# A change to a kernel

A Trainium2 kernel in raw Bass. Each change is traced through the code before it is run; then its result is given, and at the end why.

## The inputs

From the reference program:

~~~python
D_MODEL = 2048
BATCH = 1
SEQ = 512
DEPTH = 1
HEAD_DIM = D_MODEL // 16
N_HEADS_MOBA = 6
N_HEADS_FOX = 6
N_HEADS_MEM = 4
W_MOBA = N_HEADS_MOBA * HEAD_DIM
W_FOX = N_HEADS_FOX * HEAD_DIM
W_MEM = N_HEADS_MEM * HEAD_DIM
MIX_WIDTH = W_MOBA + W_FOX + W_MEM
IN_WIDTH = 4 * W_MOBA + 4 * W_FOX + N_HEADS_FOX + 2 * W_MEM
N_MEM = 256
MOBA_BLOCK = 256
MOBA_TOPK = 3
MOBA_Q_CHUNK = 16
FOX_Q_BLOCK = 128
T5_BUCKETS = 32
T5_MAX_DIST = 128
EPS = 1e-6
NEG = -1e30
kernel_name = "hybrid_moba_fox_memory_parallel_heads"
_drawn_inputs = setup_inputs
def setup_inputs(seed: int = 0) -> dict:
    key = jax.random.key(seed)
    ks = jax.random.split(key, 11)
    f32 = jnp.float32
    x = jax.random.normal(ks[0], (BATCH, SEQ, D_MODEL), f32)
    mem = jax.random.normal(ks[1], (BATCH, N_MEM, D_MODEL), f32)
    w_in = jax.random.normal(ks[2], (DEPTH, D_MODEL, IN_WIDTH), f32) * D_MODEL ** -0.5
    b_forget = 2.0 + 0.5 * jax.random.normal(ks[3], (DEPTH, N_HEADS_FOX), f32)
    w_mem_kv = jax.random.normal(ks[4], (DEPTH, D_MODEL, 2 * W_MEM), f32) * D_MODEL ** -0.5
    w_out = jax.random.normal(ks[5], (DEPTH, MIX_WIDTH, D_MODEL), f32) * MIX_WIDTH ** -0.5
    g_pre = 1.0 + 0.1 * jax.random.normal(ks[6], (DEPTH, D_MODEL), f32)
    g_post = 1.0 + 0.1 * jax.random.normal(ks[7], (DEPTH, D_MODEL), f32)
    g_mem = 1.0 + 0.1 * jax.random.normal(ks[8], (DEPTH, D_MODEL), f32)
    rel_bias = 0.5 * jax.random.normal(ks[9], (N_HEADS_MOBA, T5_BUCKETS), f32)
    return {"x": x, "mem": mem, "w_in": w_in, "b_forget": b_forget, "w_mem_kv": w_mem_kv,
            "w_out": w_out, "g_pre": g_pre, "g_post": g_post, "g_mem": g_mem,
            "rel_bias": rel_bias}
def setup_inputs(seed=0):
    import zlib
    import numpy as np
    out = dict(_drawn_inputs(seed))
    spreads = {}
    factors = {'g_mem': 2.897}
    for name, (base, spread) in spreads.items():
        noise = np.random.default_rng([zlib.crc32(name.encode()), seed]).standard_normal(out[name].shape)
        drawn = base * np.exp(spread * noise) if base else spread * noise
        out[name] = jnp.asarray(drawn.astype(out[name].dtype))
    for name, factor in factors.items():
        out[name] = (out[name] * factor).astype(out[name].dtype)
    return out
~~~

## The kernel

This version passes the check below. Parts that the changes do not touch are left out, as marked.

~~~python
import math
from contextlib import ExitStack
import numpy as np
import concourse.bass as bass
from concourse import mybir
F32 = mybir.dt.float32
F32R = mybir.dt.float32r
BF16 = mybir.dt.bfloat16
ALU = mybir.AluOpType
ACTF = mybir.ActivationFunctionType
AX_X = mybir.AxisListType.X
P = 128
D = 2048
S = 512
T2 = S // 2
KT = D // P
KH = KT // 2
QB = S // P
NMEM = 256
MB = NMEM // P
DH = 128
NA, NB, NM = 6, 6, 4
# ... lines 23 to 50 left out
TOK_A, TOK_B, TOK_C, TOK_D, TOK_E, TOK_F, TOK_G = range(7)
R11, R21, R22, R12 = range(4)
WHOLE = {TOK_A: 0, TOK_D: 1, TOK_F: 2}
LATE = {TOK_B: 0, TOK_C: 1, TOK_E: 2, TOK_G: 3}
# ... lines 55 to 76 left out
def operand(p, i):
    return MEM_PIECES + PRODUCTS * p + i
# ... lines 79 to 109 left out
class ABHead:
    def __init__(self, a):
        self.a, self.hh, self.scores, self.pt, self.y_tile = a, NM + a, 2 * NM + 4 * a, 2 * NM + 3 * a, a
        self.memory, self.v = False, NM + a
        self.forgetting = a >= NA
        self.pair_q = NM + 2 * a
        self.pair_g = self.pair_q + 1
def head_before(p):
# ... lines 118 to 120 left out
    if second:
        return ABHead(a)
    return ABHead(a - 1) if a else MHead(NM - 1)
# ... lines 124 to 129 left out
def build(nc, x, mem, w_in, b_forget, w_mem_kv, w_out, g_pre, g_post, g_mem, rel_bias, buckets, out):
    ctx = ExitStack()
    with ctx:
        base = [(nc.sbuf_base + 31) // 32 * 32]
        def place(name, shape, dt, at=None):
            off = base[0] if at is None else at
            t = nc.alloc_sbuf_tensor_at(name, shape, dt, offset=off)
            if at is None:
# ... lines 138 to 145 stand in the diff
        q, q_at = place("q", [P, 2, S], F32R)
        gate, gate_at = place("gate", [P, S], F32)
        ybuf, _ = place("ybuf", [P, S], F32)
        prob, prob_at = place("prob", [P, 2, S], F32)
        pT, pT_at = place("pT", [P, 2, QB, S], F32R)
        kv, kv_at = place("kv", [P, 4 * S], F32R)
# ... lines 152 to 160 stand in the diff
        eps, _ = place("eps", [P, 1], F32)
        gains, _ = place("gains", [P, 2, KT], F32)
        gains_neg, _ = place("gains_neg", [P, KT], F32)
        relT, _ = place("relT", [BUCKETS + 1, NA], F32)
        bfor, _ = place("bfor", [NB, 1], F32)
        wf_raw, _ = place("wf_raw", [P, KT, NB], F32)
        wf_sum, _ = place("wf_sum", [P, KH, NB], F32)
        sq, _ = place("sq", [P, 8], F32)
        part, _ = place("part", [P, QB, OCH], F32)
        stat, _ = place("stat", [P, 6, 8], F32)
        negmax, _ = place("negmax", [P, QB], F32)
        rowmax, _ = place("rowmax", [P, QB], F32)
        rowsum, _ = place("rowsum", [P, QB], F32)
        rinv, _ = place("rinv", [P, QB], F32)
        stage, _ = place("stage", [P, 4, D], F32, at=ws_at)
        memT, _ = place("memT", [P, 2, KT, NMEM], F32R, at=tok_hi_at)
        tok_f32, _ = place("tok_f32", [P, 4, KH, T2], F32, at=tok_lo_at)
        pT_mem, _ = place("pT_mem", [P, 2, MB, S], F32R, at=pT_at)
        kmv, kmv_at = place("kmv", [P, 4 * NM, NMEM], F32R, at=pT_at + 4 * 2 * MB * S)
        waste, _ = place("waste", [P, D], BF16, at=kmv_at + 4 * 8 * NMEM)
        waste_mem, _ = place("waste_mem", [P, D], BF16, at=kmv_at + 4 * 12 * NMEM)
        rstd_mem, _ = place("rstd_mem", [P, NMEM], F32, at=sm_at)
        rstd_diag, _ = place("rstd_diag", [P, MB, P], F32, at=sm_at + 4 * NMEM)
        k_mem, _ = place("k_mem", [P, NMEM], F32, at=bias_low_at)
        gain_rows, _ = place("gain_rows", [KT, 2, P], F32, at=bias_low_at + 4 * NMEM)
        ones, _ = place("ones", [P, P], F32, at=bias_low_at + 4 * 2 * NMEM)
        wf, _ = place("wf", [P, 4, KH, 38], F32R, at=pT_at)
        hot, _ = place("hot", [BUCKETS + 1, TABLE], F32, at=tok_at + 4 * 2 * 2 * KH * T2)
        table, _ = place("table", [NA, TABLE], F32, at=prob_at)
        fbuf, _ = place("fbuf", [NB, 4, S], F32, at=sm_at)
        whole_f32, _ = place("whole_f32", [P, 3, 2, KH, T2], F32, at=tok_at)
        more_ring, _ = place("more_ring", [P, 2, 2, PW], F32R, at=ws_at)
        out_five, _ = place("out_five", [P, 2, S], F32, at=kv_at + 4 * 2 * S)
        out_six, _ = place("out_six", [P, 2, S], F32, at=vT_at)
        waste_o, _ = place("waste_o", [P, S], BF16, at=sm_at + 4 * PW)
        gpost, _ = place("gpost", [P, D], F32, at=gate_at)
        o_sb = [place("o_sb0", [P, QB, 2, S], F32, at=pT_at)[0], place("o_sb1", [P, QB, 2, S], F32, at=tok_at)[0]]
        xres = [place(f"xres{s}", [P, D], F32, at=at)[0]
                for s, at in enumerate([tok_lo_at + 4 * D, tok_hi_at + 4 * D, tok_lo_at, tok_hi_at])]
        def token_operand(i):
# ... lines 201 to 206 stand in the diff
            return ctx.enter_context(nc.psum_tensor(name, [P, S], F32))
        d_ps = [pb("d_ps0"), pb("d_ps1")]
        c_ps = pb("c_ps")
        e_ps = pb("e_ps")
# ... lines 211 to 213 left out
        mem_ps = tile_ps + [c_ps, e_ps, d_ps[1], tile_ps[0]]
        v_mem_ps = [c_ps, e_ps]
        table_banks = [(c_ps, 0, S), (e_ps, S, TABLE)]
        f_ps = pt_ps[0]
        out_d = [d_ps, pt_ps]
        out_c = score_ps
        out_e = [c_ps, e_ps]
# ... lines 221 to 224 left out
        sum_dram = {(g, i): nc.dram_tensor(f"sum_dram{g}{i}", [KH * P, S], F32).ap()
                    for g in range(OUT_GROUPS) for i in SUM_OF}
        y_dram_v = y_dram.rearrange("(e p) s -> p e s", p=P)
        def sem(name):
            return ctx.enter_context(nc.semaphore(name))
# ... lines 230 to 252 left out
        used = sem("used")
# ... lines 254 to 281 left out
        f_exp = sem("f_exp")
        f_den = sem("f_den")
        f_series = sem("f_series")
        f_pool = sem("f_pool")
        f_parts = sem("f_parts")
        f_scan = sem("f_scan")
# ... lines 288 to 300 stand in the diff
        gate_tanh = sem("gate_tanh")
        gate_ready = sem("gate_ready")
        scores_done = sem("scores_done")
        max_done = sem("max_done")
# ... lines 305 to 336 left out
            return raw[:, m % RAW]
        def sum_tile(p, s):
            return sums[:, (4 * p + s) % SUMS]
        def first_taken(engine, p, half):
# ... lines 341 to 347 stand in the diff
            if p < NM:
                engine.wait_ge(gate_ready, 2 * p + 2)
            elif (p - NM) % 2:
                engine.wait_ge(gate_ready, 2 * (NM + (p - NM) // 2) + 2)
            else:
                engine.wait_ge(k_ready, 2 * ((p - NM) // 2) + 2)
# ... lines 354 to 356 left out
        def w_out_block(g, n, k):
            return w_out[0, KH * P * k:KH * P * (k + 1), S * (2 * g + n):S * (2 * g + n + 1)]
# ... lines 359 to 362 left out
        results = [(g, i, 2 * (i in (TOK_E, TOK_F)) + b, 2 * g + (i in (TOK_E, TOK_G)))
                   for g, i in OUT_PRODUCTS if i in (TOK_D, TOK_E, TOK_F, TOK_G) for b in range(2)]
        def result_count(g, i, b):
            return [r[:2] for r in results].index((g, i)) + b + 1
        def product_done(engine, g, i, b):
            if b == 0:
                engine.wait_ge(half_done, OUT_PRODUCTS.index((g, i)) + 1)
            else:
                engine.wait_ge(used, product_end(g, i))
        def result_bank(g, i, b):
            return {TOK_D: out_c, TOK_F: out_e, TOK_G: out_d[g]}[i][b]
# ... lines 374 to 378 left out
        def _(sp):
# ... lines 380 to 388 left out
            def load_memory(half):
                cols = slice(D // 2 * half, D // 2 * (half + 1))
                sp.dma_start(stage[:, 1, cols], token_tile(1)[:, cols]).then_inc(mem_landed[1][half], 16)
            def load(m, src):
# ... lines 393 to 395 left out
                elif before >= MEM_PIECES:
                    p, j = divmod(before - MEM_PIECES, 4)
                    if j == R22:
                        sp.wait_ge(lo_done, operand(p, TOK_G) + 1)
# ... lines 400 to 471 left out
            def load_y(i):
                k, t = Y_PART[i]
                sp.wait_ge(used, operand(last_pair, i) + 1)
# ... lines 475 to 492 left out
            sp.wait_ge(used, product_end(1, TOK_B))
# ... lines 494 to 496 left out
            sp.wait_ge(used, product_end(1, TOK_C))
# ... lines 498 to 507 left out
        def _(pe):
            def three(dst, lhs, rhs, start, stop):
                pe.matmul(dst, lhs[0], rhs[0], start=start, stop=False, skip_group_check=True)
                pe.matmul(dst, lhs[1], rhs[0], start=False, stop=False, skip_group_check=True)
                return pe.matmul(dst, lhs[0], rhs[1], start=False, stop=stop, skip_group_check=True)
            def weights(n):
                return ring[:, n % RING].rearrange("p h (k m) -> p h k m", m=P)
            def strip(t, between):
                if t >= 2:
                    pe.wait_ge(mem_free, t - 1)
                for half in range(2):
                    pe.wait_ge(lo_done, 2 * t + half + 1)
                    w = weights(2 * t + half)
                    for k in range(KH):
                        kt = KH * half + k
                        if t == 0 and k % 2 == 0:
                            pe.wait_ge(bank_taken, kt // 2 + 1)
                        last = three(d_ps[t % 2][:, 0:NMEM], (w[:, 0, k], w[:, 1, k]), (memT[:, 0, kt], memT[:, 1, kt]),
                                     kt == 0, kt == KT - 1)
                    last.then_inc(used, 1)
                    if half == 0:
                        between()
            def product(p, i):
                bank = {TOK_B: e_ps, TOK_F: e_ps, TOK_D: c_ps}.get(i, d_ps[p % 2])
                if i == TOK_A and p >= 2:
                    second_taken(pe, p - 2)
                if i == TOK_B and p == 0:
                    pe.wait_ge(v_ready, NM)
                if i == TOK_B and p >= 1:
                    first_taken(pe, p - 1, 1)
# ... lines 538 to 545 stand in the diff
                if p == 0 and i in LATE:
# ... lines 547 to 556 stand in the diff
                    n = 8 * pair + b
                    if b % 4 == 0:
                        for i in range(2):
                            if pair == 0:
                                pe.wait_ge(mem_landed[i][half], 16)
# ... lines 562 to 573 left out
            def turn_v_mem(m):
                pe.wait_ge(mem_free, NM + m + 1)
                if m > 1:
                    pe.wait_ge(v_ready, m - 1)
                for b in range(MB):
# ... lines 579 to 585 stand in the diff
                    pe.wait_ge(pt_ready, head.pt)
                for b in range(QB):
                    last = pe.transpose(pt_ps[1][:, P * b:P * (b + 1)], vT[:, P * b:P * (b + 1)], ident[:])
                last.then_inc(v_turned, 1)
            def scores(head, blocks):
# ... lines 591 to 593 left out
                elif blocks[0] == 0:
                    pe.wait_ge(q_ready, 2 * (head.hh + 1))
                    pe.wait_ge(k_ready, 2 * (head.a + 1))
                    pe.wait_ge(pt_ready, head.pt)
                for qb in blocks:
                    qs = (q[:, 0, P * qb:P * (qb + 1)], q[:, 1, P * qb:P * (qb + 1)])
                    if head.memory:
                        dst = score_ps[qb // 2][:, NMEM * (qb % 2):NMEM * (qb % 2 + 1)]
                        last = three(dst, qs, (kmv[:, 2 * head.m], kmv[:, 2 * head.m + 1]), True, True)
                        if qb % 2:
                            last.then_inc(scores_done, 1)
                    else:
                        n = P * (qb + 1)
                        last = three(score_ps[qb % 2][:, 0:n], qs, (kv[:, 0:n], kv[:, S:S + n]), True, True)
# ... lines 608 to 627 left out
            def prob_times_v(head):
                pe.wait_ge(pt_ready, head.pt + (2 if head.memory else 3))
                pe.wait_ge(v_ready, head.v + 1)
                bank = pt_ps[0]
                nb = MB if head.memory else QB
                for hl_v, hl_p in ((0, 0), (1, 0), (0, 1)):
                    for kb in range(nb):
# ... lines 635 to 639 left out
                        last = pe.matmul(bank[:, first:S], v, pT[:, hl_p, kb, first:S] if not head.memory else
                                         pT_mem[:, hl_p, kb, first:S],
                                         start=(hl_v, hl_p, kb) == (0, 0, 0), stop=(hl_p == 1 and kb == nb - 1),
                                         skip_group_check=True)
# ... lines 644 to 662 left out
            def spread_rstd():
                pe.wait_ge(diag_ready, MB)
                pe.matmul(c_ps[:, 0:NMEM], ones[:], rstd_diag[:], start=True, stop=True).then_inc(rstd_spread, 1)
# ... lines 666 to 681 left out
            def forget_gates(which, i, cols, first=False, final=False):
                halves = token_operand(i)
                for k in range(KH):
                    for h in range(2):
                        last = pe.matmul(f_ps[0:38, cols], wf[:, which, k], halves[h][:, k], start=first and k + h == 0,
                                         stop=final and k == KH - 1 and h == 1, skip_group_check=True)
                return last
            forget_gates(0, TOK_A, slice(0, T2), first=True)
            forget_gates(1, TOK_D, slice(0, T2))
# ... lines 691 to 697 stand in the diff
                    return
                if head.memory:
                    if i == 0:
                        scores(head, range(QB))
                    if i == 4:
# ... lines 703 to 706 left out
                elif p == head.pair_g:
# ... lines 708 to 721 left out
            for p in range(PAIRS):
                for i in range(PRODUCTS):
                    product(p, i)
                    if p == 0 and i == TOK_D:
                        pe.wait_ge(late_ready, LATE_ORDER.index(TOK_E) + 1)
                        forget_gates(2, TOK_E, slice(T2, S), final=True).then_inc(f_done, 1)
                    attention(p, i)
            def out_passes(g, i, j, b, bank):
                w = out_slot((g, i, j)).rearrange("p h (e n) -> p h e n", e=2)
                hi, lo = token_operand(i)
                cols = slice(P * b, P * (b + 1))
# ... lines 733 to 737 left out
            def before_block(g, i, b):
# ... lines 739 to 748 left out
                if i == TOK_B and g == 1:
                    pe.wait_ge(o_gained, result_count(0, TOK_F, b))
# ... lines 751 to 758 left out
            for n, (g, i, j) in enumerate(STEPS):
                bank = {TOK_D: out_c, TOK_B: out_e, TOK_F: out_e}.get(i, out_d[g])
# ... lines 761 to 770 left out
                if n == 1:
                    for b in range(2):
                        before_block(g, i, b)
                        for k in range(2):
# ... lines 775 to 777 left out
                            if b == 1:
                                last.then_inc(used, 1)
# ... lines 780 to 792 left out
                last.then_inc(used, 1)
# ... lines 794 to 812 left out
        def _(act):
            def hi(n, dst, src):
                act.activation(dst, src, ACTF.Copy).then_inc(hi_done, 1)
            def hi_mem(n):
                act.wait_ge(raw_landed[n % RAW], 16 * (n // RAW + 1))
                if n >= RING:
                    act.wait_ge(used, n - RING + 1)
                hi(n, ring[:, n % RING, 0], raw_tile(n))
            def hi_operand(p, i):
# ... lines 822 to 829 left out
                act.wait_ge(used, n - RING + 1)
                hi(n, ring[:, n % RING, 0], src)
            def hi_out(step):
# ... lines 833 to 837 left out
                if at < RING:
                    act.wait_ge(used, n - RING + 1)
                elif at < OUT_RING:
                    act.wait_ge(lo_done, operand(last_pair, TOK_F) + 1)
                else:
                    act.wait_ge(used, n - OUT_RING + 1)
# ... lines 844 to 854 left out
            def hi_memory(b0, b1):
                for b in range(b0, b1):
                    act.wait_ge(bank_turned, b + 1)
                    for j in range(2):
                        kt = 2 * b + j
                        last = act.activation(memT[:, 0, kt], turn_ps(0, b)[:, T2 * j:T2 * (j + 1)],
                                              ACTF.Copy, scale=gains[:, 0, kt:kt + 1])
                    last.then_inc(bank_hi, 1)
            def take_tokens(pair, half):
                for b in range(4 * half, 4 * half + 4):
                    act.wait_ge(bank_turned, 8 * pair + b + 1)
                    for j in range(2):
                        kt = 2 * b + j
                        k = kt % KH
                        src = turn_ps(pair, b)[:, T2 * j:T2 * (j + 1)]
                        g, g_neg = gains[:, 1, kt:kt + 1], gains_neg[:, kt:kt + 1]
                        if (pair, half) == (1, 0):
                            act.activation(tok[:, WHOLE[TOK_A], 0, k], src, ACTF.Copy, scale=g_neg)
                            last = act.activation(token_f32(TOK_B)[:, k], src, ACTF.Copy, scale=g)
                        elif (pair, half) == (1, 1):
                            act.activation(tok[:, WHOLE[TOK_D], 0, k], src, ACTF.Copy, scale=g)
                            last = act.activation(token_f32(TOK_G)[:, k], src, ACTF.Copy, scale=g)
                        elif (pair, half) == (2, 0):
                            last = act.activation(token_f32(TOK_E)[:, k], src, ACTF.Copy, scale=g)
                        else:
                            last = act.activation(tok[:, WHOLE[TOK_F], 0, k], src, ACTF.Copy, scale=g)
                    last.then_inc(bank_hi, 1)
            def hi_late(i):
                if i == TOK_B:
                    act.wait_ge(used, MEM_PIECES)
                    act.wait_ge(bank_taken, TURNS)
                if i == TOK_G:
# ... lines 887 to 918 stand in the diff
            def second_strip(p, i):
                late = i == TOK_E
                cols = slice(T2, S) if late else slice(0, T2)
                if late:
# ... lines 923 to 929 stand in the diff
                        act.wait_ge(scores_done, ABHead((p - NM) // 2).scores)
                    act.activation(kv[:, cols], src, ACTF.Copy).then_inc(k_hi, 1)
                    return
                head = MHead(p) if p < NM else ABHead((p - NM) // 2)
                if late and head.hh > 0:
                    act.wait_ge(y_raw, head.hh)
                act.activation(gate[:, cols], src, ACTF.Tanh, scale=0.5).then_inc(gate_tanh, 1)
            def hi_v(count, dst, src):
                act.wait_ge(v_turned, count + 1)
                act.activation(dst, src, ACTF.Copy).then_inc(v_hi, 1)
            def hi_v_mem(m):
                hi_v(m, kmv[:, 2 * NM + 2 * m], v_mem_ps[m % 2][:, 0:NMEM])
            def exps(head, i):
                act.wait_ge(negmax_ready, head.scores + i + 1)
                if head.memory:
# ... lines 945 to 948 left out
                    for qb in (2 * i, 2 * i + 1):
                        cols = slice(NMEM * (qb % 2), NMEM * (qb % 2 + 1))
                        last = act.activation(prob[:, i, cols], score_ps[i][:, cols], ACTF.Exp,
                                              bias=negmax[:, qb:qb + 1], accum_out=rowsum[:, qb:qb + 1])
                else:
                    n = P * (i + 1)
                    last = act.activation(prob[:, i % 2, 0:n], prob[:, i % 2, 0:n], ACTF.Exp, scale=-1.0,
                                          bias=negmax[:, i:i + 1], accum_out=rowsum[:, i:i + 1])
                last.then_inc(exp_done, 1)
            def normalise(head, pair):
                act.wait_ge(rinv_ready, 2 * head.hh + pair + 1)
                for qb in (2 * pair, 2 * pair + 1):
# ... lines 961 to 964 left out
                    act.activation(part_, part_, ACTF.Copy, scale=rinv[:, qb:qb + 1]).then_inc(prob_ready, 1)
# ... lines 966 to 972 left out
            for half in range(2):
                cols = slice(D // 2 * half, D // 2 * (half + 1))
                act.dma_start(stage[:, 0, cols], token_tile(0)[:, cols]).then_inc(mem_landed[0][half], 16)
# ... lines 976 to 983 left out
            for t in range(STRIPS_MEM):
# ... lines 985 to 992 left out
                if 1 <= t <= NM:
                    act.wait_ge(mem_free, t)
                    act.activation(kmv[:, 2 * (t - 1)], k_mem[:], ACTF.Copy).then_inc(k_hi, 1)
                if t == NM + 1:
                    for i, (bank, lo_, hi_) in enumerate(table_banks):
                        act.wait_ge(table_made, i + 1)
                        act.activation(table[:, lo_:hi_], bank[0:NA, 0:hi_ - lo_], ACTF.Copy).then_inc(table_copied, 1)
# ... lines 1000 to 1015 left out
                if t == 5:
                    act.wait_ge(forget_landed, 32)
                    act.wait_ge(wf_cleared, 2)
                    act.activation(wf[:, 0, :, 0:NB], wf_raw[:, 0:KH], ACTF.Copy, scale=-1.0)
                    act.activation(wf[:, 1, :, 0:NB], wf_raw[:, KH:KT], ACTF.Copy)
                    act.activation(wf[:, 2, :, 0:NB], wf_raw[:, 0:KH], ACTF.Copy)
                    act.activation(wf[:, 3, :, 0:NB], wf_sum[:], ACTF.Copy).then_inc(wf_hi, 1)
            hi_late(TOK_B)
            hi_v_mem(2)
            hi_operand(0, 2)
            hi_v_mem(3)
# ... lines 1027 to 1032 stand in the diff
                    second_strip(p, TOK_G)
            def after_operand(p, i):
                if i == TOK_E and p >= NM:
                    second_strip(p, TOK_E)
                if p == 0 and i == TOK_A:
                    hi_late(TOK_E)
                if p == 0 and i == TOK_B:
                    hi_late(TOK_G)
                if p == 0 and i == TOK_E:
                    act.wait_ge(f_done, 1)
                    act.activation(fbuf[:, 1], f_ps[32:32 + NB, :], ACTF.Copy).then_inc(f_low, 1)
                if p == 0 and i == TOK_G:
                    act.wait_ge(f_neg, 1)
                    act.activation(fbuf[:, 1], fbuf[:, 2], ACTF.Exp).then_inc(f_exp, 1)
# ... lines 1047 to 1057 left out
                elif head is not None and p == head.pair_g:
# ... lines 1059 to 1085 left out
            for p in range(PAIRS):
                for i in range(PRODUCTS):
# ... lines 1088 to 1093 left out
                    if p == last_pair and i == TOK_E:
                        act.wait_ge(y_landed[TOK_A], 16)
                        hi_y(TOK_A)
                    after_operand(p, i)
            def square(g, i, b):
# ... lines 1099 to 1111 left out
                act.activation(waste_o[:], src, ACTF.Square, accum_out=part[:, s, n:n + 1]).then_inc(part_done, 1)
            def out_taken(g, i):
                if i == TOK_A:
                    if g == 0:
                        act.wait_ge(bank_marked, 2)
                    else:
                        act.wait_ge(o_gained, result_count(g - 1, TOK_D, 1))
                    for b in range(2):
                        product_done(act, g, i, b)
                        act.activation(out_c[b][:], out_d[g][b][:], ACTF.Copy, scale=-1.0).then_inc(out_seeded, 1)
                if i == TOK_B:
# ... lines 1123 to 1126 left out
                    for b in range(2):
                        product_done(act, g, i, b)
                        act.activation(out_five[:, b], out_e[b][:], ACTF.Copy, scale=-1.0).then_inc(out_five_taken, 1)
                if i == TOK_C:
                    if g > 0:
                        act.wait_ge(out_less_six, 2 * g)
                    for b in range(2):
                        product_done(act, g, i, b)
                        act.activation(out_six[:, b], out_d[g][b][:], ACTF.Copy).then_inc(out_six_taken, 1)
# ... lines 1136 to 1138 left out
            def y_work(n):
                if n == 0:
                    hi_v(last_head.v, kv[:, 2 * S:3 * S], pt_ps[1][:])
                    act.wait_ge(y_landed[TOK_D], 32)
# ... lines 1143 to 1181 left out
        def _(dve):
# ... lines 1183 to 1192 left out
            def add_weights(p, i):
# ... lines 1194 to 1200 left out
                if before >= 0:
                    dve.wait_ge(lo_done, operand(before // 4, SUM_USER[before % 4]) + 1)
# ... lines 1203 to 1212 left out
                dve.tensor_tensor(sum_tile(p, s), one, two, ALU.add).then_inc(sum_done, 1)
# ... lines 1214 to 1251 left out
            def take_tokens(pair, half):
                for b in range(4 * half, 4 * half + 4):
                    dve.wait_ge(bank_hi, 8 * pair + b + 1)
                    for j in range(2):
                        kt = 2 * b + j
                        k = kt % KH
                        src = turn_ps(pair, b)[:, T2 * j:T2 * (j + 1)]
# ... lines 1259 to 1261 left out
                        if (pair, half) != (2, 0):
                            i, by = {(1, 0): (TOK_A, g_neg), (1, 1): (TOK_D, g), (2, 1): (TOK_F, g)}[(pair, half)]
                            last = scaled(tok[:, WHOLE[i], 1, k], by, tok[:, WHOLE[i], 0, k].bitcast(F32), ALU.subtract)
                        if (pair, half) == (2, 0):
                            last = scaled(token_f32(TOK_B)[:, k], g_neg, token_f32(TOK_B)[:, k], ALU.add)
                        if (pair, half) == (2, 1):
                            scaled(token_f32(TOK_C)[:, k], g, token_f32(TOK_B)[:, k], ALU.add)
                            last = scaled(token_f32(TOK_E)[:, k], g_neg, token_f32(TOK_E)[:, k], ALU.add)
                    last.then_inc(bank_taken, 1)
            def lo_late(i):
                dve.wait_ge(late_hi, LATE_ORDER.index(i) + 1)
                minus(tok_lo[:, LATE[i]], token_f32(i), tok_hi[:, LATE[i]]).then_inc(late_ready, 1)
            def gated(head):
                dve.wait_ge(pv_done, head.hh + 1)
                dve.wait_ge(gate_ready, 2 * (head.hh + 1))
                if head.hh > 0:
                    dve.wait_ge(y_stored, 16 * head.hh)
                bank = pt_ps[0]
                dve.scalar_tensor_tensor(out=ybuf[:], in0=bank[:], scalar=0.5, in1=gate[:], op0=ALU.mult,
                                         op1=ALU.mult).then_inc(y_raw, 1)
            def take_product(p, i):
# ... lines 1283 to 1292 stand in the diff
                head = MHead(p) if p < NM else ABHead((p - NM) // 2)
                half, bank = (0, c_ps) if i == TOK_D else (1, e_ps)
                cols = slice(T2 * half, T2 * (half + 1))
                dve.wait_ge(q_hi, 2 * head.hh + half + 1)
                dve.scalar_tensor_tensor(out=q[:, 1, cols], in0=bank[:, 0:T2], scalar=SCALE, in1=q[:, 0, cols].bitcast(F32),
                                         op0=ALU.mult, op1=ALU.subtract).then_inc(q_ready, 1)
            def second_strip(p, i):
                late = i == TOK_E
                cols = slice(T2, S) if late else slice(0, T2)
                low_cols = slice(S + cols.start, S + cols.stop)
                src = last_two[:] if late else d_ps[p % 2][:, 0:T2]
                if p >= NM and (p - NM) % 2 == 0:
                    head = ABHead((p - NM) // 2)
                    count = 2 * head.a + (1 if late else 2)
                    dve.wait_ge(k_hi, NM + count)
                    minus(kv[:, low_cols], src, kv[:, cols]).then_inc(k_ready, 1)
                    return
                head = MHead(p) if p < NM else ABHead((p - NM) // 2)
                count = 2 * head.hh + (1 if late else 2)
                dve.wait_ge(gate_tanh, count)
                dve.scalar_tensor_tensor(out=gate[:, cols], in0=gate[:, cols], scalar=1.0, in1=src, op0=ALU.add,
                                         op1=ALU.mult).then_inc(gate_ready, 1)
            def copy_v_mem(t):
                dve.wait_ge(used, 2 * t + 2)
                if t > NM:
                    dve.wait_ge(v_turned, t - NM)
                dve.tensor_tensor(vT[:, 0:NMEM], d_ps[t % 2][:, 0:NMEM], rstd_mem[:], ALU.mult).then_inc(mem_free, 1)
# ... lines 1320 to 1357 left out
            dve.tensor_copy(gains[:].rearrange("p g k -> p (g k)"), d_ps[0][:, 0:2 * KT]).then_inc(gain_copied, 1)
# ... lines 1359 to 1371 left out
            for t in range(STRIPS_MEM):
# ... lines 1373 to 1377 left out
                if 1 <= t <= NM:
                    dve.wait_ge(used, 2 * t)
# ... lines 1380 to 1408 left out
                if t == 4:
                    dve.wait_ge(forget_landed, 32)
                    dve.tensor_tensor(wf_sum[:], wf_raw[:, 0:KH], wf_raw[:, KH:KT], ALU.add).then_inc(wf_cleared, 1)
# ... lines 1412 to 1424 left out
            dve.tensor_tensor(token_f32(TOK_G), token_f32(TOK_G), token_f32(TOK_C), ALU.subtract).then_inc(late_f32, 1)
            lo_v_mem(3)
            lo_late(TOK_C)
            def forget_series(n):
# ... lines 1429 to 1435 left out
                elif n == 1:
                    dve.tensor_tensor(s2, e, e, ALU.mult).then_inc(f_series, 1)
                elif n == 2:
                    dve.tensor_scalar(p, s2, SERIES[0], None, ALU.mult).then_inc(f_series, 1)
                elif n < last - 1:
                    dve.scalar_tensor_tensor(out=p, in0=p, scalar=SERIES[n - 2], in1=s2, op0=ALU.add, op1=ALU.mult
                                             ).then_inc(f_series, 1)
                elif n == last - 1:
                    dve.scalar_tensor_tensor(out=p, in0=p, scalar=1.0, in1=e, op0=ALU.add, op1=ALU.mult
                                             ).then_inc(f_series, 1)
                else:
                    dve.wait_ge(f_pool, 4)
                    dve.tensor_tensor(z, p, z, ALU.subtract).then_inc(f_parts, 1)
            def before_operand(p, i):
# ... lines 1450 to 1455 stand in the diff
                    if i == 6:
                        invert(head, 1)
            def after_operand(p, i):
                if i == TOK_C:
                    take_product(p, i)
                if i in (TOK_D, TOK_F):
# ... lines 1462 to 1464 left out
                if p == 0 and i == TOK_B:
# ... lines 1466 to 1468 left out
                if p == 0 and i == TOK_E:
                    dve.wait_ge(f_low, 1)
                    dve.scalar_tensor_tensor(out=fbuf[:, 0], in0=f_ps[0:NB, :], scalar=bfor[:, 0:1], in1=fbuf[:, 1],
                                             op0=ALU.add, op1=ALU.add).then_inc(f_z, 1)
# ... lines 1473 to 1477 left out
                if p == NM - 1 and i == TOK_G:
                    dve.wait_ge(f_parts, 1)
                    dve.tensor_tensor_scan(fbuf[:, 1], fbuf[:, 3], fbuf[:, 0], 0.0, ALU.add, ALU.add).then_inc(f_scan, 1)
# ... lines 1481 to 1493 left out
                elif head is not None and p == head.pair_g:
# ... lines 1495 to 1497 left out
                    if i == 4:
                        row_max(head, 2)
                        row_max(head, 3)
                        if p == last_pair:
                            lo_y(TOK_A, 1).then_inc(y_ready, 1)
# ... lines 1503 to 1515 left out
            def lo_y(i, count, e0=0, e1=KH):
                dve.wait_ge(y_split, count)
                hi, lo = token_operand(i)
                whole, low, high = token_f32(i)[:, e0:e1], lo[:, e0:e1], hi[:, e0:e1]
# ... lines 1520 to 1525 left out
            def last_gated():
                dve.wait_ge(pv_done, NH)
                dve.wait_ge(gate_ready, 2 * NH)
                dve.wait_ge(used, OPERANDS)
# ... lines 1530 to 1533 left out
            def y_work(n):
                if n == 0:
                    lo_v(last_head.v, kv[:, 3 * S:4 * S], pt_ps[1][:], kv[:, 2 * S:3 * S])
                    lo_y(TOK_D, 3, 0, LAST_TILE)
                    lo_y(TOK_D, 3, LAST_TILE + 1, KH).then_inc(y_ready, 1)
                if n in (1, 2):
                    lo_pt(last_head, n)
                if n == 4:
                    last_gated()
                    lo_y(TOK_D, 4, LAST_TILE, LAST_TILE + 1).then_inc(y_ready, 1)
                if n == 6:
                    dve.wait_ge(y_landed[TOK_B], 16)
                    dve.wait_ge(y_landed[TOK_E], 16)
                    add_y(TOK_B, TOK_B, TOK_E, ALU.subtract)
                if n == 8:
                    dve.wait_ge(y_landed[TOK_F], 32)
# ... lines 1550 to 1552 left out
                if n == 9:
                    dve.wait_ge(y_sum, 2)
                    lo_y(TOK_B, 5).then_inc(y_ready, 1)
# ... lines 1556 to 1567 left out
                if n == 19:
                    lo_y(TOK_F, 9).then_inc(y_ready, 1)
# ... lines 1570 to 1601 left out
            def finish(m, s, meanwhile):
                dve.wait_ge(part_done, max(n for n, r in enumerate(results) if r[2] == s) + 1)
                dve.tensor_reduce(sq[:, s:s + 1], part[:, s], AX_X, ALU.add).then_inc(ssq_done, 1)
# ... lines 1605 to 1607 left out
                for j in range(OCH):
                    o = result_tile(s, j)
                    dve.wait_ge(o_gained, [r[2:] for r in results].index((s, j)) + 1)
                    dve.scalar_tensor_tensor(out=o, in0=o, scalar=stat[:, 4, s:s + 1], in1=xres[s][:, S * j:S * (j + 1)],
                                             op0=ALU.mult, op1=ALU.add).then_inc(final_done, 1)
# ... lines 1613 to 1631 left out
        def _(pool):
# ... lines 1633 to 1652 left out
            pool.tensor_tensor(s2, s2, z, ALU.subtract).then_inc(f_neg, 1)
            chain(pool.tensor_scalar(z, z, 0.0, None, ALU.min))
            pool.wait_ge(f_exp, 1)
            pool.tensor_scalar(p, e, 2.0, None, ALU.add).then_inc(f_den, 1)
            def add_term(g, i):
                pool.wait_ge(sum_copied[g, i], 16)
                for j in range(SUBS):
                    pool.dma_start(rows_of(sum_dram[g, i], j), rows_of(w_out_block(g, *DRAM_SUM[i][1]), j),
                                   accum_op=ALU.add).then_inc(sum_added[g, i], 16)
            for u in ADDED_EARLY:
                add_term(*u)
            for a in range(NA, NAB):
                pool.wait_ge(bias_landed, 16 * (a + 1))
                pool.tensor_tensor(bias[:, S - P:S], bias[:, S - P:S], mask[:], ALU.add).then_inc(bias_masked, 1)
# ... lines 1667 to 1691 left out
~~~

## The check

Each version is built for the chip and then run in the instruction-level simulator with its race detector on. The run must end, and the outputs must be finite and agree with the reference within bounds. A version can fail by a data race, a semaphore race, a deadlock, NaN or inf, wrong values, a read of memory that it has not written, or a refusal by the build. The simulator fills memory that was never written with NaN and refuses most reads of bytes that still belong to an earlier tile.

## Change 1, to the kernel above

~~~diff
--- before.py
+++ after.py
@@ -138,8 +138,8 @@
                 base[0] = off + (4 * int(np.prod(shape[1:])) + 31) // 32 * 32
             return t, off
         tok, tok_at = place("tok", [P, 3, 2, KH, T2], F32R)
-        tok_lo, tok_lo_at = place("tok_lo", [P, 4, KH, T2], F32R)
-        tok_hi, tok_hi_at = place("tok_hi", [P, 4, KH, T2], F32R)
+        late, tok_hi_at = place("late", [P, 2, 4, KH, T2], F32R)
+        tok_hi, tok_lo, tok_lo_at = late[:, 0], late[:, 1], tok_hi_at + 4 * 4 * KH * T2
         raw, raw_at = place("raw", [P, RAW, PW], F32)
         ring, ring_at = place("ring", [P, RING, 2, PW], F32R)
         sums, ws_at = place("sums", [P, SUMS, PW], F32)
@@ -152,9 +152,8 @@
         bias, sm_at = place("bias", [P, S], F32)
         bias_low, bias_low_at = place("bias_low", [P, 6 * P], F32)
         vT, vT_at = place("vT", [P, S], F32)
-        _, spare_at = place("spare", [P, T2], F32)
-        one_six, _ = place("one_six", [P, T2], F32)
-        five, _ = place("five", [P, T2], F32)
+        five, _ = place("five", [P, 2, T2], F32)
+        one_six, _ = place("one_six", [P, 2, T2], F32)
         last_two, _ = place("last_two", [P, T2], F32)
         ident, _ = place("ident", [P, P], F32)
         mask, _ = place("mask", [P, P], F32)
@@ -201,6 +200,10 @@
             if i in WHOLE:
                 return tok[:, WHOLE[i], 0], tok[:, WHOLE[i], 1]
             return tok_hi[:, LATE[i]], tok_lo[:, LATE[i]]
+        def halves(bank):
+            return bank[:].rearrange("p (h t) -> p h t", h=2)
+        def both_parts(i):
+            return tok[:, WHOLE[i]] if i in WHOLE else late[:, :, LATE[i]]
         def token_f32(i):
             return tok_f32[:, LATE[i]] if i in LATE else whole_f32[:, WHOLE[i], 1]
         def pb(name):
@@ -288,13 +291,15 @@
         c_seeded = sem("c_seeded")
         five_taken = sem("five_taken")
         six_taken = sem("six_taken")
+        low_taken = sem("low_taken")
+        merged = sem("merged")
+        five_added = sem("five_added")
         e_less_six = sem("e_less_six")
         last_two_ready = sem("last_two_ready")
         q_hi = sem("q_hi")
         q_ready = sem("q_ready")
         k_hi = sem("k_hi")
         k_ready = sem("k_ready")
-        v_copied = sem("v_copied")
         v_turned = sem("v_turned")
         v_hi = sem("v_hi")
         v_ready = sem("v_ready")
@@ -341,7 +346,7 @@
             if p < NM:
                 engine.wait_ge(q_ready, 2 * p + half + 1)
             elif (p - NM) % 2:
-                engine.wait_ge(v_copied, 2 * ((p - NM) // 2) + half + 1)
+                engine.wait_ge(merged, 3 * p + half + 1)
             else:
                 engine.wait_ge(q_ready, 2 * (NM + (p - NM) // 2) + half + 1)
         def second_taken(engine, p):
@@ -538,8 +543,6 @@
                 if i == TOK_C:
                     pe.wait_ge(c_seeded, p + 1)
                 if i == TOK_E:
-                    pe.wait_ge(six_taken, p + 1)
-                if i == TOK_F:
                     pe.wait_ge(e_less_six, p + 1)
                 if i == TOK_G:
                     pe.wait_ge(last_two_ready, p + 1)
@@ -547,10 +550,12 @@
                     pe.wait_ge(late_ready, LATE_ORDER.index(i) + 1)
                 pe.wait_ge(lo_done, operand(p, i) + 1)
                 w = weights(operand(p, i))
-                hi, lo = token_operand(i)
+                both = both_parts(i)
                 for k in range(KH):
-                    last = three(bank[:, 0:T2], (w[:, 0, k], w[:, 1, k]), (hi[:, k], lo[:, k]),
-                                 i in (TOK_A, TOK_B) and k == 0, k == KH - 1)
+                    pe.matmul(bank[:], w[:, 0, k], both[:, :, k], start=i in (TOK_A, TOK_B) and k == 0, stop=False,
+                              skip_group_check=True)
+                    last = pe.matmul(bank[:, T2:S], w[:, 1, k], both[:, 0, k], start=False, stop=k == KH - 1,
+                                     skip_group_check=True)
                 last.then_inc(used, 1)
             def turn_tiles(pair, half):
                 for b in range(4 * half, 4 * half + 4):
@@ -579,7 +584,7 @@
                     last = pe.transpose(v_mem_ps[m % 2][:, P * b:P * (b + 1)], vT[:, P * b:P * (b + 1)], ident[:])
                 last.then_inc(v_turned, 1)
             def turn_v(head):
-                pe.wait_ge(v_copied, 2 * (head.a + 1))
+                pe.wait_ge(merged, 3 * head.pair_g + 2)
                 if head.a > 0:
                     pe.wait_ge(v_ready, head.v)
                 else:
@@ -691,7 +696,7 @@
             turn_v_mem(NM - 1)
             forget_gates(3, TOK_F, slice(T2, S))
             pe.wait_ge(v_ready, NM - 1)
-            pe.matmul(c_ps[:, 0:T2], tok[:, 0, 0, 0, 0:P], tok[:, 0, 0, 0], start=True, stop=True)
+            pe.matmul(c_ps[:], tok[:, 0, 0, 0, 0:P], tok[:, 0, :, 0], start=True, stop=True)
             def attention(p, i):
                 head = head_before(p)
                 if head is None:
@@ -887,32 +892,36 @@
                     act.wait_ge(late_f32, 1)
                 act.activation(tok_hi[:, LATE[i]], token_f32(i), ACTF.Copy).then_inc(late_hi, 1)
             def take_product(p, i):
-                d = d_ps[p % 2][:, 0:T2]
                 if i in (TOK_A, TOK_B, TOK_C):
                     act.wait_ge(used, operand(p, i) + 1)
                 if i == TOK_A:
                     if p > 0:
                         first_taken(act, p - 1, 0)
-                    act.activation(c_ps[:, 0:T2], d, ACTF.Copy, scale=-1.0).then_inc(c_seeded, 1)
+                    act.activation(c_ps[:], d_ps[p % 2][:], ACTF.Copy, scale=-1.0).then_inc(c_seeded, 1)
                 if i == TOK_B:
                     if p > 0:
                         act.wait_ge(last_two_ready, p)
-                    act.activation(five[:], e_ps[:, 0:T2], ACTF.Copy, scale=-1.0).then_inc(five_taken, 1)
+                    act.activation(five[:], halves(e_ps), ACTF.Copy, scale=-1.0).then_inc(five_taken, 1)
                 if i == TOK_C:
                     if p > 0:
-                        act.wait_ge(e_less_six, p)
-                    act.activation(one_six[:], d, ACTF.Copy).then_inc(six_taken, 1)
+                        act.wait_ge(merged, 3 * p)
+                    act.activation(one_six[:], halves(d_ps[p % 2]), ACTF.Copy).then_inc(six_taken, 1)
+            def low_half(p, i):
+                n = 3 * p + [TOK_D, TOK_F, TOK_G].index(i)
+                act.wait_ge(used, operand(p, i) + 1)
+                if i == TOK_D:
+                    act.wait_ge(e_less_six, p + 1)
+                elif i == TOK_G:
+                    act.wait_ge(merged, n - 1)
+                bank = {TOK_D: c_ps, TOK_F: e_ps, TOK_G: d_ps[p % 2]}[i]
+                act.activation(one_six[:, int(i == TOK_F)], bank[:, T2:S], ACTF.Copy).then_inc(low_taken, 1)
             def first_strip(p, i):
                 half, bank = (0, c_ps) if i == TOK_D else (1, e_ps)
                 cols = slice(T2 * half, T2 * (half + 1))
-                act.wait_ge(used, operand(p, i) + 1)
                 if p >= NM and (p - NM) % 2:
-                    head = ABHead((p - NM) // 2)
-                    if half == 0:
-                        act.wait_ge(v_turned, head.v)
-                    act.activation(vT[:, cols], bank[:, 0:T2], ACTF.Copy).then_inc(v_copied, 1)
                     return
                 head = MHead(p) if p < NM else ABHead((p - NM) // 2)
+                act.wait_ge(merged, 3 * p + half + 1)
                 if half == 0:
                     act.wait_ge(scores_done, head.scores)
                 act.activation(q[:, 0, cols], bank[:, 0:T2], ACTF.Copy, scale=SCALE).then_inc(q_hi, 1)
@@ -923,7 +932,7 @@
                     act.wait_ge(last_two_ready, p + 1)
                     src = last_two[:]
                 else:
-                    act.wait_ge(used, operand(p, i) + 1)
+                    act.wait_ge(merged, 3 * p + 3)
                     src = d_ps[p % 2][:, 0:T2]
                 if p >= NM and (p - NM) % 2 == 0:
                     if late:
@@ -1027,6 +1036,8 @@
             hi_late(TOK_C)
             def before_operand(p, i):
                 take_product(p, i)
+                if i in (TOK_D, TOK_F, TOK_G):
+                    low_half(p, i)
                 if i in (TOK_D, TOK_F):
                     first_strip(p, i)
                 if i == TOK_G and p >= NM:
@@ -1283,10 +1294,23 @@
                 if i == TOK_C:
                     dve.wait_ge(six_taken, p + 1)
                     dve.wait_ge(five_taken, p + 1)
-                    dve.tensor_tensor(e_ps[:, 0:T2], e_ps[:, 0:T2], one_six[:], ALU.subtract).then_inc(e_less_six, 1)
+                    dve.tensor_tensor(halves(e_ps), halves(e_ps), one_six[:], ALU.subtract).then_inc(e_less_six, 1)
                 if i == TOK_E:
                     dve.wait_ge(used, operand(p, i) + 1)
-                    dve.tensor_tensor(last_two[:], d_ps[p % 2][:, 0:T2], five[:], ALU.add).then_inc(last_two_ready, 1)
+                    dve.tensor_tensor(five[:], five[:], halves(d_ps[p % 2]), ALU.add).then_inc(five_added, 1)
+                    dve.wait_ge(five_added, p + 1)
+                    dve.tensor_tensor(last_two[:], five[:, 0], five[:, 1], ALU.add).then_inc(last_two_ready, 1)
+            def merge(p, i):
+                dve.wait_ge(low_taken, 3 * p + [TOK_D, TOK_F, TOK_G].index(i) + 1)
+                bank = {TOK_D: c_ps, TOK_F: e_ps, TOK_G: d_ps[p % 2]}[i]
+                high, low = bank[:, 0:T2], one_six[:, int(i == TOK_F)]
+                if i != TOK_G and p >= NM and (p - NM) % 2:
+                    half = int(i == TOK_F)
+                    if half == 0:
+                        dve.wait_ge(v_turned, ABHead((p - NM) // 2).v)
+                    dve.tensor_tensor(vT[:, T2 * half:T2 * (half + 1)], high, low, ALU.add).then_inc(merged, 1)
+                else:
+                    dve.tensor_tensor(high, high, low, ALU.add).then_inc(merged, 1)
             def first_strip(p, i):
                 if p >= NM and (p - NM) % 2:
                     return
@@ -1450,6 +1474,8 @@
                 head = head_before(p)
                 if i == TOK_E:
                     take_product(p, i)
+                if i in (TOK_D, TOK_F, TOK_G):
+                    merge(p, i)
                 if head is not None and not head.memory and p == head.pair_g:
                     if i == 3:
                         invert(head, 0)
~~~

### Trace

**Step 1. The hunks, in order.**
- Placement: `late` [P,2,4,KH,T2] replaces `tok_lo` and `tok_hi`. The hi part comes first, and `tok_lo_at = tok_hi_at + 32768`.
- Placement: `spare` (1024 B), `one_six` (1024 B) and `five` (1024 B) become `five` [P,2,T2] (2048 B) and `one_six` [P,2,T2] (2048 B), right after `vT`.
- Helpers `halves` and `both_parts` are added.
- Semaphores `low_taken`, `merged` and `five_added` are added. `v_copied` goes.
- `first_taken` and `turn_v` wait on `merged`.
- PE `product`: E waits `e_less_six`, F loses its wait, and each k issues one 512-column and one 256-column matmul.
- The dummy matmul covers all of `c_ps`.
- ACT: full-bank copies for seed, five and six. `low_half` is added, and the strips wait on `merged`.
- DVE: full-bank subtract, a two-step `last_two`, and `merge`.

**Step 2. Do the two matmuls form the product?** `both[:, :, k]` is [P,2,256], hi then lo. `w_hi` times it gives columns 0:256 = hi·hi and 256:512 = hi·lo. `w_lo` times `both[:,0,k]` adds lo·hi into `bank[:, T2:S]`. The sum of the two halves is what `three` computed. The output is 512 fp32 = 2048 B, one bank. With `start` at k=0 the first matmul covers the full bank, and the Trainium skill (PSUM page) says that this clears the bank's bits and sets those of its columns, so the second matmul adds. For `late` the step between hi and lo is 4·8·256 = 8192 elements, which fits 16 bits. Legal.

**Step 3. Does the seeded `c_ps` accumulate in its upper half?** D uses `start=False` over ACT's seed. The same page says that ACT writes do not set the bits, so a matmul must have done so. `pe.matmul(c_ps[:], ..., tok[:, 0, :, 0], start=True...)` now writes all 512 columns and closes this. `e_ps` is started by B over 512 columns, and `d_ps` by A likewise.

**Step 4. Aliases of the token area.** `memT` at `tok_hi_at` takes 2·16·256·4 = 32768 B, exactly the hi part. `tok_f32` at `tok_lo_at` takes 4·8·256·4 = 32768 B, exactly the lo part. `xres` uses the first 16384 B of each part, as slots B and C. Swapping the order of the parts changes no pairing. `hot` and `o_sb1` lie inside `tok`.

**Step 5. PE waits.** E used to wait `six_taken`. DVE waits `six_taken` before it increments `e_less_six`, so the new wait is stronger. F follows E on PE and inherits it. `c_ps` at pair p+1 is seeded after `first_taken(act, p, 0)`: for p = 5 that is `merged` ≥ 16, which is 3·5+1, D's merge. Half 1 gives 17, the F merge. `turn_v` waits 3·pair_g+2 = 17 for head 0, which is also F's merge. The counts agree.

**Step 6. `one_six` reuse.** At C of pair p, ACT waits `merged` ≥ 3p, so all merges of the previous pair have read it. D's `low_half` waits `e_less_six` ≥ p+1, so the subtract has read both parts. For G, n = 3p+2 and the wait is `merged` ≥ 3p+1, so D's merge has read part 0. F writes part 1, which the subtract has already released. Closed.

**Step 7. `five`.** ACT waits `last_two_ready` ≥ p before rewriting it, and DVE waits `five_added` between its two adds. Among these accesses the order holds.

**Step 8. Who else lies over the moved bytes?** Offsets from `sm_at`:
- `bias` 0–2048
- `bias_low` 6·128·4 = 3072 B, 2048–5120
- `vT` 5120–7168
- formerly `spare` 7168–8192, now `five[:, 0]` 7168–8192
- `five[:, 1]` 8192–9216

`fbuf` is [NB,4,S] F32 at `sm_at`: 4·512·4 = 8192 B, so 0–8192 on partitions 0–5. `fbuf[:, 3]` is 6144–8192, and its columns 256:512 are 7168–8192. The old `spare` covered exactly that tail. Now `five[:, 0]` shares it.

`out_six` at `vT_at` needs 4096 B, 5120–9216, and so covers `vT` and `five`. It is written in the output phase, after PE has passed G of the last pair, which waits `last_two_ready`. That alias closes; the `fbuf` one needs its lifetime.

**Step 9. Is `fbuf[:, 3]` live while `five` is in use?** DVE writes z to `fbuf[:, 0]` (`f_z`) after E of p=0. ACT writes `fbuf[:, 1]` as the Exp of `fbuf[:, 2]` at p=0, G, incrementing `f_exp`. Pool then runs `pool.tensor_scalar(p, e, 2.0, ...).then_inc(f_den, 1)`. The definitions of `z`, `e`, `s2` and `p` are left out, but the uses fit rows 0, 1, 2 and 3. DVE ends with `z = p - z`, and at p = 3, G the scan adds `fbuf[:, 3]` and `fbuf[:, 0]`. That scan is printed, so row 3 holds needed data up to pair 3 whatever the names. The series steps read and write that row in between.

**Step 10. Accesses to `five[:, 0]` in that window.** At p = 1, B, ACT runs `act.activation(five[:], halves(e_ps), ...)` over all 128 partitions, after `used` and `last_two_ready` ≥ 1. The latter was raised at E of p=0, before Pool's `f_den` write. Pool waits `f_exp` and then writes row 3. ACT goes on after `f_exp` with no printed wait on `f_den`, `f_series` or `f_parts`. Two engines write 7168–8192 on partitions 0–5 with nothing ordering them. ACT's writes at p = 2 and 3 likewise meet DVE's series instructions on row 3.

**Step 11. Could unseen waits order it?** Even then the values fail. `five` at p = 3, B or E overwrites `p` before the scan unless the whole row were produced afterwards, and DVE rewrites `five` at E of each pair. The scan would then read bytes of row 3 that `five` wrote last. Ordering would only move the failure from a race to a refused read of bytes that belong to another tile.

**Step 12. Space and remaining places.** Growth is 1024 B. `RAW`, `RING` and `SUMS` are left out, so no total can be formed. The loop lines that place `before_operand` are left out too, so a cycle between `low_half` and `merge` cannot be shown: each waits only on the other's earlier step.

**Step 13. Weighing.** The product arithmetic and new counters hold. The removed `spare` was the tail of `fbuf`, and `five` now sits there while the forget gates are being computed. With the race detector on, the unordered ACT write against Pool's and DVE's row 3 should be met first. A refused read of bytes that belong to another tile is the fallback if hidden waits order everything; a build refusal for space is less likely.

Verdict before the run: it fails with a data race (chance of passing: 4 in 100).

### Result

The version failed with a data race.

~~~text
RaceCondition: Single-core race (core 0)
WRITE(five_63) without proper synchronization with prior op WRITE(fbuf_97) which is Pool instruction #17, but this WRITE is only synchronized with Pool instructions through #15.
Prior Instruction I-10796 :  PL TensorScalarPtr wait:S[f_exp]>=1 out=[dt.float32@fbuf_97_set+1536:[[2048, 6], [1, 512]]] in=[dt.float32@fbuf_97_set+512:[[2048, 6], [1, 512]], 2] op0=AluOpType.add reverse0=False op1=AluOpType.bypass reverse1=False apply_transpose=False is_tensor_scalar_addr=False is_scalar_tensor_tensor=False is_tensor_tensor_scan=False negate_second_output=False  update:S[f_den]++1
Current Instruction I-6514 : ACT Activation wait:S[last_two_ready]>=1 out=[dt.float32@five_63_set:[[512, 128], [1, 512]]] in=[dt.float32@e_ps_set:[[512, 128], [1, 512]], 0, -1, 0] func=ActivationFunctionType.Copy  update:S[five_taken]++1
~~~

## Trying a fix

Step 10 found this fault. Pool's `f_den` write goes to `fbuf_97` at element 1536, row 3, bytes 6144–8192. ACT's `five_63` write, waiting only `last_two_ready` ≥ 1, reaches 7168–9216. A repair can keep `five` off 7168–8192; restoring the `spare` placement does that without touching any wait.

~~~diff
--- before.py
+++ after.py
@@ -153,4 +153,5 @@
         bias_low, bias_low_at = place("bias_low", [P, 6 * P], F32)
         vT, vT_at = place("vT", [P, S], F32)
+        _, spare_at = place("spare", [P, T2], F32)
         five, _ = place("five", [P, 2, T2], F32)
         one_six, _ = place("one_six", [P, 2, T2], F32)
~~~

With `spare` at 7168–8192, `five` starts at 8192, where `fbuf` ends, so neither a race nor a lost row remains there. `out_six` then covers `vT`, `spare` and `five[:, 0]`, whose last readers precede `last_two_ready`. Placement grows by another 1024 B; `RAW`, `RING` and `SUMS` are left out, so a refusal for space is possible. A second fault in the `low_half` and `merge` handshake could also surface, though the printed counts agree. Chance of passing: 77 in 100.

The patched version was refused by the build.

~~~text
AssertionError: SBUF tensor sq_76 [229344, 229376) overlaps the runtime-reserved last 8 bytes [229368, 229376) of each SBUF partition; it must end at or below offset 229368
  line 1716, in kernel: build(nc, *args)
  line 168, in build: sq, _ = place("sq", [P, 8], F32)
  line 136, in place: t = nc.alloc_sbuf_tensor_at(name, shape, dt, offset=off)
~~~

### A second try, on top of the first

The first try's cause was not refuted, because nothing ran; its patch fell short on space. The message puts `sq` at 229344–229376 against a limit of 229368. Behind it still come `part` with 64 bytes (`OCH` = 4, as `S * j` walks over `D`), `stat` with 192 and four slots of 32, the last holding 16 used bytes. `rinv` would end at 229744, so 376 bytes must be saved. `wf_raw` is 16·6·4 = 384 bytes and is last read, in the printed lines, at t = 4 and t = 5, before the forget gates are computed. Placed over `spare` at 7168 it costs nothing, and `rinv` ends at 229360. Its printed reads precede Pool's write to `fbuf` row 3 through `wf_cleared` and `f_exp`; `five` stays clear at 8192.

~~~diff
--- before.py
+++ after.py
@@ -164,5 +164,5 @@
         relT, _ = place("relT", [BUCKETS + 1, NA], F32)
         bfor, _ = place("bfor", [NB, 1], F32)
-        wf_raw, _ = place("wf_raw", [P, KT, NB], F32)
+        wf_raw, _ = place("wf_raw", [P, KT, NB], F32, at=spare_at)
         wf_sum, _ = place("wf_sum", [P, KH, NB], F32)
         sq, _ = place("sq", [P, 8], F32)
~~~

The placements now end at 229360, 8 bytes under the limit, and `five` no longer meets `fbuf`. The new alias joins `wf_raw` to row 3 of `fbuf` and to `out_six`, both written later. Left-out reads of `wf_raw` for the low parts of `wf` likely precede the gate products, hence `f_done` and `f_exp`. What stays open is a fault in the new merge handshake that the race hid. Chance of passing: 80 in 100.

The patched version passed the check.

The run confirms that the placements fit and that `five` and `fbuf` no longer race; the patched version was not run on a chip. It cures the fault by making their bytes disjoint, adds no wait and keeps the whole change. It gives up free space: `rinv` ends 8 bytes under the limit, by the try's count. That every reader of `wf_raw` precedes the write to row 3 rested partly on left-out lines; the detector raised no objection. The first try's text says that the last readers of `vT` precede `last_two_ready`; that is wrong. `turn_v` waits for F's merge, which DVE does after it has raised `last_two_ready` at E of the same pair. What keeps `out_six` off `vT` is that it is written only in the output phase, and ACT's `hi_v` in `y_work` waits for the last head's `v_turned`; the lines that place these calls are partly left out.

## Why change 1 failed

Tiles placed with `at=` may share bytes only while the lives of the data in those bytes do not overlap. Before the change `spare`, which no printed line reads or writes, held the tail of `fbuf`, so no wait was needed between `fbuf` and `five`.

A second rule bound the repair: the placements must end at or below offset 229368. Restoring `spare` alone broke it. As far as the printed lines show, laying `wf_raw` over `spare` is sound because its readers finish before row 3 is first written.

A chip could be harmed too: by the Trainium skill's architecture page engines run in parallel and unsynchronised access to the same memory is a real hazard. Either write could land last, and ACT's would put projection values in the forget-gate series.

The trace in hindsight. The forecast was right, and steps 8 to 10 decided it. One slip: step 12 says of `low_half` and `merge` that "each waits only on the other's earlier step". In fact `low_half` also waits for `used` and, at D, for `e_less_six`, and `merge` can wait for `v_turned`. Step 9 inferred row 3 for `p` from left-out definitions; the +1536 offset settles it. Step 10's meetings with the DVE series at pairs 2 and 3, and step 11's refused read, are likely but not run; both rest partly on left-out lines. The space doubt is settled: the failing version's 1024 B of growth fitted, and the first try's further 1024 B did not. The patched version passed, so no fault of the new handshake lay hidden behind the race in this check.

To carry over. When a change removes or moves a named but unused buffer, add up every tile placed with `at=` from an earlier offset, since the filler may be the tail of an overlay. Then check how long that overlay lives against the new tile's first write, and whether the space left can hold the filler again.
